# A change to a kernel

A Trainium2 kernel in raw Bass. Each change is traced through the code before it is run; then its result is given, and at the end why.

## The inputs

From the reference program:

~~~python
D_MODEL = 1024
BATCH = 1
SEQ = 256
DEPTH = 2
CHUNK = 64
Q_BLOCK = 128
HEAD_DIM = 64
FOX_HEADS = 8
FOX_DIM = FOX_HEADS * HEAD_DIM
GLA_HEADS = 4
GLA_DK = 64
GLA_DV = 128
GLA_QK = GLA_HEADS * GLA_DK
GLA_V = GLA_HEADS * GLA_DV
GLA_RANK = 16
GLA_TAU = 16.0
MIX_WIDTH = FOX_DIM + GLA_V
IN_COLS = 3 * FOX_DIM + FOX_HEADS + 2 * GLA_QK + 2 * GLA_V + GLA_RANK
S5_GROUP = 16
S5_GROUPS = D_MODEL // S5_GROUP
S5_STATE = 64
D_FF = 2816
N_EXPERTS = 8
TOP_K = 2
EXPERT_FF = 2816
N_EVEN = (DEPTH + 1) // 2
N_ODD = DEPTH // 2
EPS = 1e-6
N_MIXERS = 2
D_PLE = 256
RMS_EPS = 1e-6
SSD_EXPAND = 2
SSD_D_INNER = SSD_EXPAND * D_MODEL
SSD_HEAD_DIM = 64
SSD_HEADS = SSD_D_INNER // SSD_HEAD_DIM
SSD_GROUPS = 8
SSD_D_STATE = 128
SSD_CONV = 5
SSD_CHUNK = 128
SSD_BC = SSD_GROUPS * SSD_D_STATE
SSD_CONV_DIM = SSD_D_INNER + 4 * SSD_BC
SSD_IN_DIM = SSD_D_INNER + SSD_CONV_DIM + 2 * SSD_HEADS
GRID_W = 64
NA_HEAD_DIM = 64
NA_HEADS = D_MODEL // NA_HEAD_DIM
NA_WIN_ROWS = 8
def setup_inputs(seed=0):
    out = dict(first_inputs(seed))
    for name, value in second_inputs(seed + 1).items():
        if name != "x":
            out[name + "_2"] = value
    return out
def setup_inputs(seed=0):
    import zlib
    import numpy as np
    out = dict(_drawn_inputs(seed))
    spreads = {}
    factors = {'e_gla_b2': 8.0,
     'e_gla_norm': 3.807,
     'o_norm_mix': 6.099,
     'o_mod_mix_b': 3.305,
     'o_lam_re': 64.0,
     'o_log_dt': 2.887,
     'o_b_re': 3.283,
     'o_c_re': 2.778,
     'o_c_im': 3.23,
     'ffn1_norm_2': 4.876,
     'mix_norm_2': 2.843,
     'ffn2_norm_2': 7.508,
     'ple_norm_2': 58.613,
     'ple_post_norm_2': 44.857,
     'ssd_d_2': 64.0,
     'ssd_norm_2': 3.977,
     'na_q_norm_2': 28.363,
     'na_k_norm_2': 28.62,
     'na_rpb_2': 64.0,
     'ssd_conv_b_2': 5.815}
    for name, (base, spread) in spreads.items():
        noise = np.random.default_rng([zlib.crc32(name.encode()), seed]).standard_normal(out[name].shape)
        drawn = base * np.exp(spread * noise) if base else spread * noise
        out[name] = __import__('jax').numpy.asarray(drawn.astype(out[name].dtype))
    for name, factor in factors.items():
        out[name] = (out[name] * factor).astype(out[name].dtype)
    return out
~~~

## The kernel

This version passes the check below. Parts that the changes do not touch are left out, as marked.

~~~python
import math
from contextlib import ExitStack
import concourse.bass as bass
from concourse import mybir
F32 = mybir.dt.float32
F32R = mybir.dt.float32r
I32 = mybir.dt.int32
U32 = mybir.dt.uint32
ALU = mybir.AluOpType
ACT = mybir.ActivationFunctionType
P = 128
D = 1024
T = 256
FF = 2816
KD = D // P
KF = FF // P
COLS = 256
SETS = 3
GU_UNITS = FF // COLS
DN_UNITS = D // COLS
E_EXP = 8
# ... lines 22 to 28 stand in the diff
class Unit:
    def __init__(self, c, v=0):
        self.c, self.v, self.r = c, v, c % SETS
    def at(self, d):
        return self.v * SETS + (self.c + d)
    def full(self):
        return self.v * 16 + 16 * (self.c // SETS + 1)
class Tally:
    def __init__(self, sem):
        self.sem, self.n, self.v = sem, 0, 0
    def up(self, ins):
        ins.then_inc(self.sem, 1)
        self.n += 1
    def wait(self, eng):
        eng.wait_ge(self.sem, self.v + self.n)
def program(nc, A, out, stages=ORDER):
    base, n_units = {}, 0
    for name in stages:
        base[name] = n_units
        n_units += STAGE_UNITS[name]
    ctx = ExitStack()
    def sb(name, shape, dt=F32):
        return ctx.enter_context(nc.sbuf_tensor(name, shape, dt))
    def sb_both(name, shape):
        with nc.sbuf_tensor(name + "_r", shape, F32R) as rounded:
            pass
        return sb(name, shape), rounded
    def sem(name):
        return ctx.enter_context(nc.semaphore(name))
    ring, ring_r = sb_both("ring", [P, 2 * SETS, 11 * COLS])
    xT = sb("xT", [P, KD, T])
# ... lines 60 to 68 stand in the diff
    window = sb("window", [P, 64])
    parity = sb("parity", [P, 10])
    s5c = sb("s5c", [P, 4, 32])
# ... lines 72 to 81 left out
    ones = sb("ones", [P, T])
    mirror = sb("mirror", [P, P])
    halves = sb("halves", [P, P])
# ... lines 85 to 91 stand in the diff
    c_raw_cols = sb("c_raw_cols", [P, KD])
    csil = sb("csil", [P, KD])
    small = sb("small", [P, 128])
    banks = [ctx.enter_context(nc.psum_tensor(f"bank{i}", [P, 512], F32)) for i in range(8)]
    bank_sum, bank_x = banks[7], banks[6]
    slot_full = [sem(f"slot_full{i}") for i in range(2 * SETS)]
    unit_done = sem("unit_done")
    evac = sem("evac")
    silu_ready = sem("silu_ready")
    sq_ready, sum_ready, std_ready, h_ready = (sem(s) for s in ("sq_ready", "sum_ready", "std_ready", "h_ready"))
# ... lines 102 to 107 left out
    vec_tr = sem("vec_tr")
    vec_ready = sem("vec_ready")
# ... lines 110 to 116 stand in the diff
     b_zero, b_exp, c_exp, bc_tr, bc_cp) = (sem(n) for n in (
        "prm_in", "s5_dt", "s5_expo", "s5_mag", "s5_red", "s5_sin", "s5_rows", "s5_tr", "s5_cols", "range_ready",
        "sin_ready", "tab_ready", "raw_in", "b_zero", "b_exp", "c_exp", "bc_tr", "bc_cp"))
    bu_ready, bu_turned, turned, scanned, back_c, w_ready, w_used, y_ready, y_read, y_gelu, glu_sig = (
        sem(n) for n in ("bu_ready", "bu_turned", "turned", "scanned", "back_c", "w_ready", "w_used", "y_ready", "y_read",
                         "y_gelu", "glu_sig"))
# ... lines 123 to 133 left out
        sem(n) for n in ("rpb_in", "qk_raw", "qk_sq", "qk_sum", "qk_std", "qk_ready"))
# ... lines 135 to 143 left out
        sem(n) for n in ("gla_scores", "gla_masked", "gla_out", "gla_sq", "gla_sum", "gla_std", "gla_done"))
    score_ready, score_max, prob_exp, prob_ready, prob_tr, prob_cp, head_out, heads_read = (
        sem(n) for n in ("score_ready", "score_max", "prob_exp", "prob_ready", "prob_tr", "prob_cp", "head_out", "heads_read"))
    xg_low, hid_turned, hid_high, hid_low = (sem(n) for n in ("xg_low", "hid_turned", "hid_high", "hid_low"))
    w_high, w_low, h_high, h_low, act_high, act_low = (
        sem(n) for n in ("w_high", "w_low", "h_high", "h_low", "act_high", "act_low"))
    v_chain, a_chain, p_chain = sem("v_chain"), sem("a_chain"), sem("p_chain")
    def w3(name, *idx):
        a = A[name]
        for i in idx:
            a = a[i]
        return a.rearrange("(k p) m -> p k m", p=P)
# ... lines 156 to 198 left out
    def x_whole():
        head = {}
        at, now, nx, blocks = {}, (x_ready, 1), 1, KD - 2
        before = dict(even_in="em", even_ffn="ef", s5_in="om", moe="of", final="final", ffn1_0="ffn1_0", ssd_in="mix_0",
# ... lines 203 to 217 left out
    def slot(u, s, kk, rounded=False):
        return (ring_r if rounded else ring)[:, 2 * u.r + s, 0:kk * COLS].rearrange("p (k m) -> p k m", m=COLS)
    def repeat(eng, first, count, body, outer=0):
# ... lines 221 to 229 left out
    def area(first, n, width=T):
        return arena[:, first * T:(first + n) * T].rearrange("p (k t) -> p k t", t=width)
    has = lambda name: name in stages
# ... lines 233 to 236 left out
    DH = 64
    fox_q, fox_k, fox_v = area(0, 4), area(4, 4), area(8, 4, 2 * T)
    gla_q, gla_k, gla_v, gla_g = area(12, 2), area(14, 2), area(16, 4, 2 * T), area(20, 4)
    gla_b, gla_qd = area(24, 2), area(26, 2)
    gla_kd = area(28, 6)
    gla_a = area(34, 6, 3 * P)
    gla_o, gla_osq = area(40, 4), area(44, 4)
    gate_in, gate_low, soft = area(48, 3), area(51, 1), area(52, 3)
# ... lines 245 to 253 stand in the diff
            self.first, self.heads, self.q, self.k, self.v, self.out = first, heads, q, k, v, out
            self.widths, self.mask, self.bias = widths, mask, bias
        def part(self, h):
            return slice(DH * (h % 2), DH * (h % 2) + DH)
        def span(self, a):
            return slice(self.widths[0] * a, self.widths[0] * a + self.widths[a])
    FOX = Attention(0, 8, fox_q, fox_k, fox_v, lambda j: act[:, j, :], (P, T),
# ... lines 261 to 289 left out
    HIGH, LOW = slice(0, P), slice(P, T)
# ... lines 291 to 314 left out
    def gate_up_high(stage, u, s):
        last = (base[stage] + GU_UNITS - 1) % SETS
        return high_area((MOE_HIGH if stage == "moe" else 0) + 16 * ((u.r - last - 1) % SETS) + KD * s, KD)
    def down_high(i, s, stage=None):
        return high_area((MOE_HIGH if stage == "moe" else 0) + 24 * (i % 2) + 11 * s, 11)
    def slots_before(stage, i):
        if stage == "moe":
            return i * 2
        return (i + (SPLIT.index(stage) * STAGE_UNITS[stage] + (STAGE_UNITS["moe"] if has("moe") else 0))) * 2
    def next_unit(u):
# ... lines 325 to 334 stand in the diff
        def both(layer, u, i, *mod):
            early(*mod)
# ... lines 337 to 357 left out
    with nc.Block() as block:
        @block.sync
        def _(sp):
# ... lines 361 to 363 left out
            def load(u, s, src):
                kk, m = src.shape[1], src.shape[2]
                sp.dma_start(slot(u, s, kk)[:, :, 0:m], src).then_inc(slot_full[2 * u.r + s], 16)
# ... lines 367 to 378 left out
            def freed(u):
                if u.c >= SETS or not isinstance(u.v, int):
                    sp.wait_ge(unit_done, u.at(1 - SETS))
            def columns(stage, w, count=None, first=0):
                def body(u, i):
                    freed(u)
                    for s in range(2):
                        load(u, s, w[:, :, bass.ds(i * (2 * COLS) + s * COLS, COLS)])
                if stage == "mod_em":
                    for i in range(6):
                        if i == SETS:
                            small_loads()
                        body(Unit(i), i)
                    return
                repeat(sp, base[stage] + first, count or STAGE_UNITS[stage], body)
# ... lines 394 to 401 left out
            def even_ffn():
# ... lines 403 to 412 left out
            def ffn(stage, w_gate, w_up, w_down):
                def body(u, i):
                    freed(u)
                    for s, w in enumerate((w_gate, w_up)):
                        load(u, s, w[:, :, bass.ds(i * COLS, COLS)])
                repeat(sp, base[stage], GU_UNITS, body)
                rows_halved(base[stage] + GU_UNITS, w_down, DN_UNITS)
# ... lines 420 to 436 stand in the diff
                    even_ffn()
                if stage in ("s5_in", "s5_glu", "s5_out"):
                    columns(stage, w3(dict(s5_in="o_w_in", s5_glu="o_w_glu", s5_out="o_w_o")[stage], 0))
                if stage == "moe":
                    first = base[stage]
                    kinds = [A[n][0].rearrange("e (k p) m -> e p k m", p=P) for n in ("o_exp_gate", "o_exp_up", "o_exp_down")]
                    with sp.Fori(0, E_EXP) as e:
# ... lines 444 to 450 left out
                        for i in range(DN_UNITS):
                            u = Unit(first + GU_UNITS + i, e * 5)
                            freed(u)
                            sp.sem_inc(down_freed, 1)
# ... lines 455 to 482 left out
        def _(pool):
# ... lines 484 to 538 left out
            def s5_cosines():
                for c in range(NS // 4):
# ... lines 541 to 544 left out
                    nc.gpsimd.tensor_scalar(t, t, -2.0, 1.0, ALU.mult, ALU.add).then_inc(tab_ready, 1)
            def s5_main():
# ... lines 547 to 549 left out
                for i in range(NS + 1):
# ... lines 551 to 555 left out
                    if i >= 1:
# ... lines 557 to 563 left out
                        nc.gpsimd.tensor_tensor(u1[:, 1, :], u1[:, 1, :], u2[:, 0, :], ALU.add).then_inc(w_ready, 1)
            def ssd():
                for g in range(9):
# ... lines 567 to 572 left out
                    if g >= 1:
                        j = g - 1
# ... lines 575 to 600 stand in the diff
                    s5_cosines()
                if stage == "s5_in":
# ... lines 603 to 606 left out
        def _(pe):
# ... lines 608 to 624 left out
            def banks_free(u):
                if u.c >= SETS or not isinstance(u.v, int):
                    pe.wait_ge(evac, u.at(1 - SETS))
            def wide(u, kk, rhs, ready=None):
                banks_free(u)
                for s in range(2):
                    pe.wait_ge(slot_full[2 * u.r + s], u.full())
                    w = slot(u, s, kk)
                    for t in range(2):
                        for k in range(kk):
                            if ready and s == t == 0:
                                ready(k)
                            i = mm(banks[2 * u.r + s][:, t * T:(t + 1) * T], w[:, k, t * P:(t + 1) * P], rhs(k),
                                   start=(k == 0), stop=(k == kk - 1))
                i.then_inc(unit_done, 1)
            def tokens_first(u, kk, lhs, width=COLS):
                banks_free(u)
                for s in range(2):
                    pe.wait_ge(slot_full[2 * u.r + s], u.full())
                    for a in range(2):
                        for k in range(kk):
                            i = mm(banks[2 * u.r + s][:, a * COLS:(a + 1) * COLS], lhs(k, a), slot(u, s, kk)[:, k, :],
                                   start=(k == 0), stop=(k == kk - 1))
                i.then_inc(unit_done, 1)
            def deep(u, kk, rhs, ready=None):
# ... lines 650 to 659 left out
                i.then_inc(unit_done, 1)
            def norm(name):
# ... lines 662 to 666 left out
                i.then_inc(sum_ready, 1)
# ... lines 668 to 672 left out
            def mod_sums(u, parts, bank):
                for s in range(2):
                    for t in range(2):
                        i = mm(bank[:, 2 * s + t:2 * s + t + 1], parts[:, s, t * P:(t + 1) * P], ones[:, 0:1],
                               start=True, stop=True)
                i.then_inc(unit_done, 1)
            def mod_em():
                pe.wait_ge(x_ready, 1)
                for i in range(6):
                    u = Unit(base["mod_em"] + i)
                    banks_free(u)
# ... lines 684 to 700 stand in the diff
                mod_in_ffn(pe, first, lambda u, i: wide(u, KD, h, ready if u.c == first else None), modulation,
                           lambda u, i: deep(u, KF, lambda k: act[:, k, :], hidden if i == 0 else None))
            def ffn(stage, name):
# ... lines 704 to 717 left out
                def gate_up(u, i):
# ... lines 719 to 729 left out
                    ins.then_inc(unit_done, 1)
# ... lines 731 to 735 left out
                def down(i):
# ... lines 737 to 747 left out
                    ins.then_inc(unit_done, 1)
# ... lines 749 to 752 left out
            def attention(at, banks_ready):
# ... lines 754 to 764 left out
                def turn(h):
                    g = at.first + h
                    pe.wait_ge(prob_ready, g + 1)
                    if h >= 2:
                        pe.wait_ge(prob_cp, g - 1)
                    bank = banks[2 + h % 2]
                    for a in range(2):
# ... lines 772 to 778 stand in the diff
                    g = at.first + h
                    pe.wait_ge(prob_cp, g + 1)
                    if h >= 4 and h % 2 == 0:
                        pe.wait_ge(heads_read, g // 2 - 1)
                    bank = banks[4 + (h // 2) % 2]
                    late = P if at.widths[0] == P else 0
                    mm(bank[at.part(h), 0:T], at.v[:, 0, h * DH:(h + 1) * DH], probsT[:, h % 2, 0:T], start=True, stop=False)
# ... lines 786 to 800 stand in the diff
                ready = h_of("em")
                u = Unit(first)
                banks_free(u)
                for s, n in ((0, 8), (1, 16)):
                    pe.wait_ge(slot_full[2 * u.r + s], u.full())
                    for k in range(KD):
                        if s == 0:
                            ready(k)
# ... lines 809 to 826 stand in the diff
                    kd = gla_kd[:, 2 * (i % 3):2 * (i % 3) + 2, :]
                    for hd in range(4):
                        part = slice(DH * (hd % 2), DH * (hd % 2) + DH)
                        q = gla_qd[part, hd // 2, i * GB:(i + 1) * GB]
                        for s in range(2 if i >= NB // 2 else 1):
                            col = i * GB if s == 0 else T + i * GB - P
# ... lines 833 to 845 left out
                attention(FOX, lambda: pe.wait_ge(gla_done, 1))
                pe.wait_ge(heads_read, n_fox // 2)
            def s5_prep():
# ... lines 849 to 852 left out
            def s5_in():
# ... lines 854 to 1174 left out
        def _(se):
# ... lines 1176 to 1202 left out
            def even_ffn():
# ... lines 1204 to 1208 left out
            def ffn(stage, name):
# ... lines 1210 to 1213 left out
                def down(i):
                    u = Unit(first + GU_UNITS + i)
                    se.wait_ge(unit_done, u.at(-1))
                    for s in range(2):
                        high_part(u, s, 11, down_high(i, s))
                def hidden(u, i):
                    se.wait_ge(evac, u.at(1))
                    pair = act[:, 2 * i:2 * i + 2, :] if isinstance(i, int) else act[:, bass.ds(i * 2, 2), :]
                    high = act_hi[:, 2 * i:2 * i + 2, :] if isinstance(i, int) else act_hi[:, bass.ds(i * 2, 2), :]
                    activation(high, pair, ACT.Copy).then_inc(act_high, 1)
                def step(u, i):
                    if u.c == first + GU_UNITS - 1:
                        down(0)
                    else:
                        se.wait_ge(unit_done, u.at(2 - SETS))
# ... lines 1229 to 1233 left out
                for k in range(KD):
                    se.wait_ge(h_ready, KD * H_BEFORE[name] + k + 1)
                    activation(h_hi[:, k, :], hT[:, k, :], ACT.Copy).then_inc(h_high, 1)
# ... lines 1237 to 1241 left out
            def silu(u):
                se.wait_ge(unit_done, u.at(1))
                if u.c >= SETS or not isinstance(u.v, int):
                    se.wait_ge(evac, u.at(1 - SETS))
                activation(silu_g[:, u.r, :], banks[2 * u.r][:, :], ACT.Silu).then_inc(silu_ready, 1)
            def store(stage, i, dst, func=ACT.Copy, scale=1.0):
                u = Unit(base[stage] + i)
                se.wait_ge(unit_done, u.at(1))
                for s in range(2):
                    ins = activation(dst(s), banks[2 * u.r + s][:, :], func, scale=scale)
                ins.then_inc(evac, 1)
            def flat(t):
                return t.rearrange("p k t -> p (k t)")
            def by_half(v, s):
                return v[:, :, s * COLS:(s + 1) * COLS]
            def store_tokens(stage, i, v, col0=0):
                u = Unit(base[stage] + i)
                se.wait_ge(unit_done, u.at(1))
                for s in range(2):
                    ins = activation(v[:, :, col0 + s * COLS:col0 + (s + 1) * COLS],
                                     banks[2 * u.r + s][:, :].rearrange("p (a m) -> p a m", a=2), ACT.Copy)
                ins.then_inc(evac, 1)
            def softplus_of_minus_abs(x, p):
                tally.up(activation(x[1], x[0], ACT.Abs))
                tally.wait(se)
                tally.up(activation(x[1], x[1], ACT.Exp, scale=-1.0))
                tally.wait(se)
                activation(x[1], x[1], ACT.Ln, bias=ones[0:p, 0:1]).then_inc(soft_ready, 1)
            def attention(at):
                def exps(h):
# ... lines 1272 to 1278 stand in the diff
                    g = at.first + h
                    se.wait_ge(prob_tr, g + 1)
                    if h >= 2:
                        se.wait_ge(head_out, g - 1)
                    n = sum(at.widths)
                    activation(probsT[:, h % 2, 0:n], banks[2 + h % 2][:, 0:n], ACT.Copy).then_inc(prob_cp, 1)
# ... lines 1285 to 1297 stand in the diff
                se.wait_ge(cols_in, 16 * (len(COL_LOADS) + 3))
                u = Unit(base[st])
                se.wait_ge(unit_done, u.at(1))
                activation(gate_in[0:8, 2, :], banks[2 * u.r][0:8, 0:T], ACT.Identity, bias=small[0:8, FB_COL:FB_COL + 1])\
                    .then_inc(gate_x, 1)
# ... lines 1303 to 1322 stand in the diff
                    se.wait_ge(key_raw, i + 1)
                    w = P if i < NB // 2 else T
                    kd = gla_kd[:, 2 * (i % 3):2 * (i % 3) + 2, 0:w]
# ... lines 1326 to 1333 stand in the diff
                    se.wait_ge(gla_out, 2 * j + 2)
                    activation(flat(gla_osq[:, 2 * j:2 * j + 2, :]), banks[4 + j][:, :], ACT.Square).then_inc(gla_sq, 1)
# ... lines 1336 to 1340 left out
            def s5_prep():
                se.wait_ge(prm_in, 48)
                activation(prm(3, 2), prm(2, 2), ACT.Exp).then_inc(s5_dt, 1)
                se.wait_ge(s5_expo, 1)
                activation(prm(6), prm(7), ACT.Exp).then_inc(s5_mag, 1)
                se.wait_ge(s5_red, 1)
                activation(prm(8), prm(5), ACT.Sin)
                activation(prm(9), prm(5), ACT.Sin, scale=0.5).then_inc(s5_sin, 1)
            def s5_tables():
                for c in range(NS // 4):
# ... lines 1351 to 1354 left out
                    activation(r, r, ACT.Sin, scale=0.5).then_inc(sin_ready, 1)
            def s5_in():
# ... lines 1357 to 1374 left out
            def s5_glu():
# ... lines 1376 to 1381 left out
            def moe():
# ... lines 1383 to 1440 left out
                def hidden_high(u, i, e):
                    se.wait_ge(hid_turned, e * GU_UNITS + (i + 1))
                    dst = act_r[:, 2 * i:2 * i + 2, HIGH] if isinstance(i, int) else act_r[:, bass.ds(i * 2, 2), HIGH]
# ... lines 1444 to 1496 left out
            def na():
# ... lines 1498 to 1506 left out
                for c in range(4):
                    u = Unit(first + c)
                    dst = (na_q, na_k)[c // 2]
# ... lines 1510 to 1564 left out
        def _(ve):
# ... lines 1566 to 1592 left out
            def mod_products(u, parts, before):
                for s in range(2):
                    ve.wait_ge(slot_full[2 * u.r + s], u.full())
                for k in range(KD):
                    for s in range(2):
                        w, c = slot(u, s, KD)[:, k, :], csil[:, k:k + 1]
                        if k == 0:
                            ins = nc.vector.tensor_scalar(parts[:, s, :], w, c, None, ALU.mult)
                        else:
                            ve.wait_ge(mod_dve, before + (2 * (k - 1) + s + 1))
# ... lines 1603 to 1608 stand in the diff
                dst, bias = ((mods[:, m, col:col + 4], vc[:, 2, 24 * m + col:24 * m + col + 4]) if isinstance(i, int) else
                             (mods[:, m, bass.ds(col, 4)], vc[:, 2, bass.ds(col + 24 * m, 4)]))
# ... lines 1611 to 1617 stand in the diff
                ve.wait_ge(csil_ready, 1)
# ... lines 1619 to 1629 left out
            def even_ffn():
                norm("ef")
                first = base["even_ffn"]
                def gate_up(u, i):
                    ve.wait_ge(silu_ready, i + (silus[0] + 1))
# ... lines 1635 to 1641 stand in the diff
                    ve.wait_ge(unit_done, u.at(1))
                    add_to_x(u, i, lambda k: mods[:, 1, 16 + k:17 + k])
# ... lines 1644 to 1647 left out
            def add_to_x(u, i, gate):
                x = xT[:, 2 * i:2 * i + 2, :].rearrange("p k t -> p (k t)")
                if not callable(gate):
                    nc.vector.scalar_tensor_tensor(out=x, in0=banks[u.r * 2][:, :], scalar=gate, in1=x,
                                                   op0=ALU.mult, op1=ALU.add).then_inc(evac, 1)
# ... lines 1653 to 1657 left out
                ins.then_inc(evac, 1)
            def gate_times_up(u, i):
                nc.vector.tensor_tensor(act[:, bass.ds(i * 2, 2), :].rearrange("p k t -> p (k t)"), silu_g[:, u.r, :],
                                        banks[2 * u.r + 1][:, :], ALU.mult).then_inc(evac, 1)
            def low_part(u, s, kk, high, before):
                ve.wait_ge(w_high, before + (s + 1))
                nc.vector.tensor_tensor(slot(u, s, kk, rounded=True), slot(u, s, kk), as_f(high), ALU.subtract).then_inc(w_low, 1)
            def ffn(stage, name, gate):
# ... lines 1666 to 1696 left out
                for i in range(DN_UNITS):
# ... lines 1698 to 1700 left out
                    ve.wait_ge(unit_done, u.at(1))
                    add_to_x(u, i, gate)
            def like(t, mask):
                return t.rearrange("p (b c) -> p b c", c=64) if len(mask.shape) == 3 else t
            def attention(at):
# ... lines 1706 to 1716 stand in the diff
                    nc.vector.tensor_scalar(row_max[:, h % 2, :], row_max[:, h % 2, :], -1.0, None, ALU.mult).then_inc(score_max, 1)
                def divide(h):
                    ve.wait_ge(prob_exp, at.first + h + 1)
# ... lines 1720 to 1726 stand in the diff
                    if step < at.heads:
# ... lines 1728 to 1738 stand in the diff
                tally.wait(ve)
# ... lines 1740 to 1745 stand in the diff
                tally.wait(ve)
# ... lines 1747 to 1752 left out
                for j in range(2):
                    b = gla_b[:, j, :].rearrange("p (n t) -> p n t", t=GB)
                    tally.up(nc.vector.tensor_tensor(gla_qd[:, j, :].rearrange("p (n t) -> p n t", t=GB), b,
# ... lines 1756 to 1761 stand in the diff
                    w = P if i < NB // 2 else T
# ... lines 1763 to 1767 left out
                def key(i):
# ... lines 1769 to 1771 left out
                    nc.vector.tensor_tensor(kd, kd, gla_k[:, :, 0:w], ALU.mult).then_inc(key_ready, 1)
                for i in range(3):
                    raw(i)
# ... lines 1775 to 1780 stand in the diff
                        raw(i + 3)
# ... lines 1782 to 1793 left out
                nc.vector.tensor_tensor(act[:, 4:8, :], gla_o[:, :, :], gla_g[:, :, :], ALU.mult).then_inc(gla_done, 1)
                attention(FOX)
            def s5_prep():
# ... lines 1797 to 1841 left out
            def s5_in():
# ... lines 1843 to 1898 left out
            def s5_glu():
# ... lines 1900 to 2108 left out
            def na():
# ... lines 2110 to 2112 left out
                for c in range(4):
# ... lines 2114 to 2119 left out
                    nc.vector.scalar_tensor_tensor(out=t, in0=t, scalar=gain, in1=rs[:, :], op0=ALU.mult, op1=ALU.mult).then_inc(qk_ready, 1)
                attention(NA)
            def out_product(stage, gate):
                for i in range(STAGE_UNITS[stage]):
                    u = Unit(base[stage] + i)
                    ve.wait_ge(unit_done, u.at(1))
# ... lines 2126 to 2131 left out
                    ins.then_inc(evac, 1)
            def ple(stage):
# ... lines 2134 to 2145 left out
                nc.vector.tensor_tensor(xT[:, :, :], xT[:, :, :], act[:, 8:16, :], ALU.add).then_inc(x_ready, 1)
            for stage in stages:
# ... lines 2148 to 2154 stand in the diff
                if stage == "even_out":
                    out_product(stage, lambda m: mods[:, 0, 16 + m:17 + m])
# ... lines 2157 to 2170 left out
                if stage == "ssd_out":
                    for i in range(4):
                        u = Unit(base[stage] + i)
                        ve.wait_ge(unit_done, u.at(1))
# ... lines 2175 to 2207 left out
~~~

## The check

Each version is built for the chip and then run in the instruction-level simulator with its race detector on. The run must end, and the outputs must be finite and agree with the reference within bounds. A version can fail by a data race, a semaphore race, a deadlock, NaN or inf, wrong values, a read of memory that it has not written, or a refusal by the build. The simulator fills memory that was never written with NaN and refuses most reads of bytes that still belong to an earlier tile.

## Change 1, to the kernel above

~~~diff
--- before.py
+++ after.py
@@ -22,7 +22,7 @@
 EPS = 1e-6
 NEG = -1e30
 STAGE_UNITS = dict(
-    mod_em=6, even_in=7, mod_ef=6, s5_prep=0, even_out=2, even_ffn=15 + 12, s5_tab=0, s5_in=2, s5_glu=2, s5_out=2,
+    mod_em=6, even_in=13, mod_ef=0, s5_prep=0, even_out=2, even_ffn=15 + 12, s5_tab=0, s5_in=2, s5_glu=2, s5_out=2,
     moe=15 * E_EXP, final=0, ffn1_0=15, ssd_in=17, ssd_out=4, ffn2_0=15, ple_0=4, ffn1_1=15, na_in=6, na_out=2,
     ffn2_1=15, ple_1=4)
 ORDER = list(STAGE_UNITS)
@@ -60,9 +60,9 @@
     hT, hT_r = sb_both("hT", [P, KD, T])
     sq, sq_r = sb_both("sq", [P, KD, T])
     act, act_r = sb_both("act", [P, KF, T])
-    store_area, store_area_r = sb_both("store_area", [P, 72 * T])
-    arena = store_area[:, 0:64 * T]
-    ptmp, rs = store_area[:, 64 * T:68 * T], store_area[:, 68 * T:72 * T]
+    store_area, store_area_r = sb_both("store_area", [P, 85 * T])
+    arena = store_area[:, 0:77 * T]
+    rs, ptmp = store_area[:, 77 * T:81 * T], store_area[:, 81 * T:85 * T]
     silu_g = sb("silu_g", [P, SETS, 2 * T])
     gla_w2 = sb("gla_w2", [16, T])
     ramp = sb("ramp", [P, T])
@@ -85,7 +85,7 @@
     causal = sb("causal", [P, 3, P])
     upper = sb("upper", [P, 3, P])
     lower = sb("lower", [P, 3, P])
-    vrows = sb("vrows", [P, 5, P])
+    vrows = store_area[:, 72 * T:72 * T + 5 * P].rearrange("p (t q) -> p t q", q=P)
     vc = sb("vc", [P, 5, P])
     mods = sb("mods", [P, 4, 24])
     gains = sb("gains", [P, 4, KD])
@@ -110,7 +110,6 @@
     csil_ready = sem("csil_ready")
     mod_ready = sem("mod_ready")
     mod_dve = sem("mod_dve")
-    mod_pool = sem("mod_pool")
     out_tr, out_cp, out_done = sem("out_tr"), sem("out_cp"), sem("out_done")
     cols_in = sem("cols_in")
     (prm_in, s5_dt, s5_expo, s5_mag, s5_red, s5_sin, s5_rows, s5_tr, s5_cols, range_ready, sin_ready, tab_ready, raw_in,
@@ -245,9 +244,11 @@
     fox_cum = area(55, 1)
     EVEN = [(1536, 8, 3080, 16), (1544, COLS, 1800, COLS), (2056, COLS, 2312, COLS), (0, COLS, 256, COLS),
             (512, COLS, 768, COLS), (1024, COLS, 1280, COLS), (2568, COLS, 2824, COLS)]
+    MIX_AT, EF_AT = (0, 1, 3, 5, 7, 9, 11), (2, 4, 6, 8, 10, 12)
     GB = 32
     NB = T // GB
-    probs, probsT = area(56, 4, 2 * T), area(60, 4, 2 * T)
+    PROBS = 4
+    probs, probsT = area(64, 8, 2 * T), area(60, 4, 2 * T)
     p_tok, pT = act[:, 16:18, :], act[:, 18:20, :]
     class Attention:
         def __init__(self, first, heads, q, k, v, out, widths, mask, bias):
@@ -325,10 +326,7 @@
         return Unit(u.c + 1, u.v)
     MOD_STEPS = 2 * KD
     em_parts = lambda i: area(2 * i, 2)
-    ef_parts = lambda i: sq[:, 2 * (i % 4):2 * (i % 4) + 2, :]
     ffn_mod_parts = lambda i: sq[:, 2 * i:2 * i + 2, :]
-    EF_AT = {1: 0, 2: 1, 3: 2, 6: 3, 7: 4, 8: 5}
-    ef_bank = lambda i: (bank_x, bank_sum)[i % 2]
     def mod_weights(name):
         return A[name][0].rearrange("(p k) m -> p k m", p=P)
     def mod_in_ffn(eng, first, gate_up, modulation, down, early=lambda *a: None):
@@ -420,17 +418,24 @@
             def ffn2(stage, name, i):
                 gu = w3(f"{name}_w_gu_2", i)
                 ffn(stage, gu[:, :, 0:FF], gu[:, :, FF:2 * FF], w3(f"{name}_w_down_2", i))
-            MODW = dict(mod_em="e_mod_mix_w", mod_ef="e_mod_ffn_w")
-            for stage in stages:
-                if stage in MODW:
-                    columns(stage, mod_weights(MODW[stage]))
-                if stage == "even_in":
-                    w = w3("e_w_in", 0)
-                    for i, (c0, n0, c1, n1) in enumerate(EVEN):
-                        u = Unit(base[stage] + i)
-                        freed(u)
+            def even_in():
+                w, mod = w3("e_w_in", 0), mod_weights("e_mod_ffn_w")
+                for at in range(STAGE_UNITS["even_in"]):
+                    u = Unit(base["even_in"] + at)
+                    freed(u)
+                    if at in MIX_AT:
+                        c0, n0, c1, n1 = EVEN[MIX_AT.index(at)]
                         load(u, 0, w[:, :, c0:c0 + n0])
                         load(u, 1, w[:, :, c1:c1 + n1])
+                    else:
+                        col = EF_AT.index(at) * 2 * COLS
+                        for s in range(2):
+                            load(u, s, mod[:, :, col + s * COLS:col + (s + 1) * COLS])
+            for stage in stages:
+                if stage == "mod_em":
+                    columns(stage, mod_weights("e_mod_mix_w"))
+                if stage == "even_in":
+                    even_in()
                 if stage == "even_out":
                     columns(stage, w3("e_w_o", 0))
                 if stage == "even_ffn":
@@ -575,26 +580,7 @@
                         pool.wait_ge(pair_read, 2 * j + 2)
                         y = arena[:, 2 * j * T:(2 * j + 2) * T].rearrange("p (k t) -> p k t", t=T)
                         nc.gpsimd.tensor_tensor(y, y, act[:, 2 * j:2 * j + 2, :], ALU.mult).then_inc(y_gated, 1)
-            def mod_ef():
-                for i in range(6):
-                    u = Unit(base["mod_ef"] + i)
-                    if i == 0:
-                        pool.wait_ge(sum_ready, 1)
-                    if i >= 4:
-                        pool.wait_ge(unit_done, base["mod_ef"] + i - 3)
-                    for s in range(2):
-                        w = slot(u, s, KD)
-                        pool.wait_ge(slot_full[2 * u.r + s], u.full())
-                        tally.up(nc.gpsimd.tensor_tensor(w, w, csil[:, :].rearrange("p (k m) -> p k m", m=1).to_broadcast([P, KD, COLS]),
-                                                         ALU.mult))
-                        for n in (4, 2):
-                            tally.wait(pool)
-                            tally.up(nc.gpsimd.tensor_tensor(w[:, 0:n, :], w[:, 0:n, :], w[:, n:2 * n, :], ALU.add))
-                        tally.wait(pool)
-                        nc.gpsimd.tensor_tensor(ef_parts(i)[:, s, :], w[:, 0, :], w[:, 1, :], ALU.add).then_inc(mod_pool, 1)
             for stage in stages:
-                if stage == "mod_ef":
-                    mod_ef()
                 if stage == "s5_prep":
                     s5_angles()
                 if stage == "s5_tab":
@@ -684,17 +670,21 @@
                     pe.wait_ge(mod_dve, MOD_STEPS * (i + 1))
                     mod_sums(u, em_parts(i), banks[2 * u.r])
             def mod_ef(i):
-                u = Unit(base["mod_ef"] + i)
-                pe.wait_ge(mod_pool, 2 * (i + 1))
-                pe.wait_ge(evac, base["mod_ef"] + max(i - 1, 0))
-                mod_sums(u, ef_parts(i), ef_bank(i))
+                u = Unit(base["even_in"] + EF_AT[i])
+                pe.wait_ge(mod_dve, 6 * MOD_STEPS + KD * (i + 1))
+                w = ring[:, 2 * u.r:2 * u.r + 2, 0:COLS]
+                for s in range(2):
+                    for t in range(2):
+                        col = 4 * i + 2 * s + t
+                        ins = mm(bank_sum[:, col:col + 1], w[:, s, t * P:(t + 1) * P], ones[:, 0:1], start=True, stop=True)
+                ins.then_inc(unit_done, 1)
             def even_ffn():
                 norm("ef")
                 first = base["even_ffn"]
                 ready = h_of("ef")
                 def modulation(u, which, i, place):
                     banks_free(u)
-                    pe.wait_ge(mod_dve, (i + (6 * which + 7)) * MOD_STEPS)
+                    pe.wait_ge(mod_dve, (i + (6 * which + 7)) * MOD_STEPS + 6 * KD)
                     mod_sums(u, ffn_mod_parts(place), banks[2 * u.r])
                 def hidden(k):
                     pe.wait_ge(evac, first + max(k // 2 * 2, 1))
@@ -772,7 +762,7 @@
                         for b in range(at.widths[a] // P):
                             col = b * T + a * P - (P if b == 1 and at.widths[0] == P else 0)
                             i = nc.tensor.transpose(bank[:, col:col + P],
-                                                    probs[:, h % 2, at.widths[0] * a + b * P:at.widths[0] * a + (b + 1) * P],
+                                                    probs[:, h % PROBS, at.widths[0] * a + b * P:at.widths[0] * a + (b + 1) * P],
                                                     ident[:, :])
                     i.then_inc(prob_tr, 1)
                 def outputs(h):
@@ -786,15 +776,13 @@
                     mm(bank[at.part(h), late:T], at.v[:, 1, h * DH:(h + 1) * DH], probsT[:, h % 2, T:2 * T - late],
                        start=False, stop=True).then_inc(head_out, 1)
                 banks_ready()
-                for step in range(at.heads + 2):
+                for step in range(at.heads + 3):
                     if step < at.heads:
                         scores(step)
-                    if 0 <= step - 1 < at.heads:
-                        turn(step - 1)
-                    if step >= 2:
-                        outputs(step - 2)
-                    if at is FOX and has("mod_ef") and step in EF_AT:
-                        mod_ef(EF_AT[step])
+                    if 0 <= step - 2 < at.heads:
+                        turn(step - 2)
+                    if step >= 3:
+                        outputs(step - 3)
             def even_mixer():
                 norm("em")
                 first = base["even_in"]
@@ -809,18 +797,24 @@
                         i = mm(banks[2 * u.r + s][0:n, 0:T], slot(u, s, KD)[:, k, 0:n], h(k), start=(k == 0), stop=(k == KD - 1))
                 i.then_inc(unit_done, 1)
                 by_token = lambda k, a: hT[:, k, a * P:(a + 1) * P]
-                wide(Unit(first + 1), KD, h)
-                tokens_first(Unit(first + 2), KD, by_token)
+                wide(Unit(first + MIX_AT[1]), KD, h)
+                mod_ef(0)
+                tokens_first(Unit(first + MIX_AT[2]), KD, by_token)
                 pe.wait_ge(evac, first + 1)
                 pe.wait_ge(cols_in, 16 * (len(COL_LOADS) + 3))
                 for j in range(2):
                     i = mm(bank_x[:, j * T:(j + 1) * T], gla_w2[:, j * P:(j + 1) * P], soft[0:16, 2, :], start=True, stop=True)
                 i.then_inc(decay_ps, 1)
-                wide(Unit(first + 3), KD, h)
-                wide(Unit(first + 4), KD, h)
-                tokens_first(Unit(first + 5), KD, by_token)
-                wide(Unit(first + 6), KD, h)
-                pe.wait_ge(evac, first + 7)
+                mod_ef(1)
+                wide(Unit(first + MIX_AT[3]), KD, h)
+                mod_ef(2)
+                wide(Unit(first + MIX_AT[4]), KD, h)
+                mod_ef(3)
+                tokens_first(Unit(first + MIX_AT[5]), KD, by_token)
+                mod_ef(4)
+                wide(Unit(first + MIX_AT[6]), KD, h)
+                mod_ef(5)
+                pe.wait_ge(evac, first + MIX_AT[6] + 1)
                 pe.wait_ge(query_ready, 1)
                 for i in range(NB):
                     pe.wait_ge(key_ready, i + 1)
@@ -1272,7 +1266,7 @@
                     g = at.first + h
                     se.wait_ge(score_max, g + 1)
                     for a in range(2):
-                        ins = activation(probs[:, h % 2, at.span(a)], probs[:, h % 2, at.span(a)], ACT.Exp,
+                        ins = activation(probs[:, h % PROBS, at.span(a)], probs[:, h % PROBS, at.span(a)], ACT.Exp,
                                          bias=row_max[:, h % 2, a:a + 1], accum_out=row_sum[:, h % 2, a:a + 1])
                     ins.then_inc(prob_exp, 1)
                 def copy(h):
@@ -1285,13 +1279,13 @@
                 def read(j):
                     se.wait_ge(head_out, at.first + 2 * j + 2)
                     activation(at.out(j), banks[4 + j % 2][:, 0:T], ACT.Copy).then_inc(heads_read, 1)
-                for step in range(at.heads + 3):
+                for step in range(at.heads + 4):
                     if step < at.heads:
                         exps(step)
-                    if 0 <= step - 1 < at.heads:
-                        copy(step - 1)
-                    if step >= 4 and step % 2 == 0:
-                        read(step // 2 - 2)
+                    if 0 <= step - 2 < at.heads:
+                        copy(step - 2)
+                    if step >= 5 and step % 2 == 1:
+                        read((step - 5) // 2)
             def even_mixer():
                 norm("em")
                 st = "even_in"
@@ -1303,20 +1297,24 @@
                 activation(soft[0:16, 2, :], banks[2 * u.r + 1][0:16, 0:T], ACT.Copy).then_inc(evac, 1)
                 se.wait_ge(gate_x, 1)
                 softplus_of_minus_abs((gate_in[0:8, 2, :], gate_low[0:8, 0, :]), 8)
-                store(st, 1, lambda s: flat(gla_q if s == 0 else gla_k))
-                store_tokens(st, 2, gla_v)
+                store(st, MIX_AT[1], lambda s: flat(gla_q if s == 0 else gla_k))
+                se.sem_inc(evac, 1)
+                store_tokens(st, MIX_AT[2], gla_v)
+                se.sem_inc(evac, 1)
                 se.wait_ge(decay_ps, 1)
                 for j in range(2):
                     tally.up(activation(gate_in[:, j, :], bank_x[:, j * T:(j + 1) * T], ACT.Identity, bias=vcol("e_gla_b2", j)))
                 tally.wait(se)
-                se.wait_ge(evac, base[st] + 3)
+                se.wait_ge(evac, base[st] + MIX_AT[2] + 1)
                 nc.scalar.activation(soft[:, 0:2, :], gate_in[:, 0:2, :], ACT.Abs).then_inc(decay_x, 1)
                 se.wait_ge(decay_x, 1)
                 tally.up(activation(soft[:, 0:2, :], soft[:, 0:2, :], ACT.Exp, scale=-1.0))
                 tally.wait(se)
                 activation(soft[:, 0:2, :], soft[:, 0:2, :], ACT.Ln, bias=ones[:, 0:1]).then_inc(soft_ready, 1)
-                store(st, 3, lambda s: flat(fox_q[:, 2 * s:2 * s + 2, :]), scale=DH ** -0.5)
-                store(st, 4, lambda s: flat(fox_k[:, 2 * s:2 * s + 2, :]))
+                store(st, MIX_AT[3], lambda s: flat(fox_q[:, 2 * s:2 * s + 2, :]), scale=DH ** -0.5)
+                se.sem_inc(evac, 1)
+                store(st, MIX_AT[4], lambda s: flat(fox_k[:, 2 * s:2 * s + 2, :]))
+                se.sem_inc(evac, 1)
                 se.wait_ge(query_raw, 1)
                 activation(gla_qd[:, :, :], gla_qd[:, :, :], ACT.Exp, scale=1.0 / 16.0).then_inc(query_exp, 1)
                 def key(i):
@@ -1326,8 +1324,10 @@
                     activation(kd, kd, ACT.Exp, scale=-1.0 / 16.0).then_inc(key_exp, 1)
                 for i in range(3):
                     key(i)
-                store_tokens(st, 5, fox_v)
-                store(st, 6, lambda s: flat(gla_g[:, 2 * s:2 * s + 2, :]), ACT.Silu)
+                store_tokens(st, MIX_AT[5], fox_v)
+                se.sem_inc(evac, 1)
+                store(st, MIX_AT[6], lambda s: flat(gla_g[:, 2 * s:2 * s + 2, :]), ACT.Silu)
+                se.sem_inc(evac, 1)
                 for i in range(3, NB):
                     key(i)
                 for j in range(2):
@@ -1603,6 +1603,15 @@
                             ins = nc.vector.scalar_tensor_tensor(out=parts[:, s, :], in0=w, scalar=c, in1=parts[:, s, :],
                                                                  op0=ALU.mult, op1=ALU.add)
                         ins.then_inc(mod_dve, 1)
+            def products_in_place(u, before):
+                for s in range(2):
+                    ve.wait_ge(slot_full[2 * u.r + s], u.full())
+                w = lambda k: ring[:, 2 * u.r:2 * u.r + 2, k * COLS:(k + 1) * COLS]
+                nc.vector.tensor_scalar(w(0), w(0), csil[:, 0:1], None, ALU.mult).then_inc(mod_dve, 1)
+                for k in range(1, KD):
+                    ve.wait_ge(mod_dve, before + k)
+                    nc.vector.scalar_tensor_tensor(out=w(0), in0=w(k), scalar=csil[:, k:k + 1], in1=w(0),
+                                                   op0=ALU.mult, op1=ALU.add).then_inc(mod_dve, 1)
             def mod_out(u, m, i, bank):
                 ve.wait_ge(unit_done, u.at(1))
                 col = i * 4
@@ -1611,7 +1620,8 @@
                 nc.vector.tensor_tensor(dst, bank[:, 0:4], bias, ALU.add).then_inc(evac, 1)
             def mod_gain(m, last):
                 name = ("e_norm_mix", "e_norm_ffn", "o_norm_mix", "o_norm_ffn")[m]
-                ve.wait_ge(evac, last + 1)
+                if last is not None:
+                    ve.wait_ge(evac, last + 1)
                 nc.vector.scalar_tensor_tensor(out=gains[:, m, :], in0=mods[:, m, KD:2 * KD], scalar=1.0,
                                                in1=vcol(name, 0, KD), op0=ALU.add, op1=ALU.mult).then_inc(mod_ready, 1)
             def mod_em():
@@ -1635,7 +1645,7 @@
                     gate_times_up(u, i)
                 def products(u, which, i, place):
                     ve.wait_ge(unit_done, u.at(1 - 2 * SETS))
-                    mod_products(u, ffn_mod_parts(place), (i + (6 * which + 6)) * MOD_STEPS)
+                    mod_products(u, ffn_mod_parts(place), (i + (6 * which + 6)) * MOD_STEPS + 6 * KD)
                 def modulation(u, which, i, place):
                     mod_out(u, 2 + which, i, banks[2 * u.r])
                 def down(u, i):
@@ -1706,11 +1716,11 @@
                 def maxima(h):
                     g = at.first + h
                     ve.wait_ge(score_ready, g + 1)
-                    if h >= 2:
-                        ve.wait_ge(prob_tr, g - 1)
+                    if h >= PROBS:
+                        ve.wait_ge(prob_tr, g - PROBS + 1)
                     for a in range(2):
                         tally.up(nc.vector.tensor_tensor_reduce(
-                            out=like(probs[:, h % 2, at.span(a)], at.mask(h, a)), in0=like(banks[h % 2][:, at.span(a)], at.mask(h, a)),
+                            out=like(probs[:, h % PROBS, at.span(a)], at.mask(h, a)), in0=like(banks[h % 2][:, at.span(a)], at.mask(h, a)),
                             in1=at.mask(h, a), scale=1.0,
                             scalar=-3e38, op0=ALU.add, op1=ALU.max, accum_out=row_max[:, h % 2, a:a + 1]))
                     tally.wait(ve)
@@ -1720,7 +1730,7 @@
                     tally.up(nc.vector.reciprocal(row_inv[:, h % 2, :], row_sum[:, h % 2, :]))
                     tally.wait(ve)
                     for a in range(2):
-                        ins = nc.vector.tensor_scalar(probs[:, h % 2, at.span(a)], probs[:, h % 2, at.span(a)],
+                        ins = nc.vector.tensor_scalar(probs[:, h % PROBS, at.span(a)], probs[:, h % PROBS, at.span(a)],
                                                       row_inv[:, h % 2, a:a + 1], None, ALU.mult)
                     ins.then_inc(prob_ready, 1)
                 for step in range(at.heads + 1):
@@ -1728,11 +1738,11 @@
                         maxima(step)
                     if step >= 1:
                         divide(step - 1)
-                    if at is FOX and has("mod_ef") and step in EF_AT:
-                        i = EF_AT[step]
-                        mod_out(Unit(base["mod_ef"] + i), 1, i, ef_bank(i))
             def even_mixer():
                 norm("em")
+                def products(i):
+                    products_in_place(Unit(base["even_in"] + EF_AT[i]), 6 * MOD_STEPS + KD * i)
+                products(0)
                 ve.wait_ge(soft_ready, 1)
                 x = gate_in[0:8, 2, :]
                 tally.up(nc.vector.tensor_scalar(x, x, 0.0, None, ALU.min))
@@ -1740,6 +1750,7 @@
                 tally.up(nc.vector.tensor_tensor(x, x, gate_low[0:8, 0, :], ALU.subtract))
                 tally.wait(ve)
                 tally.up(nc.vector.tensor_tensor_scan(fox_cum[0:8, 0, :], ones[0:8, :], x, 0.0, ALU.mult, ALU.subtract))
+                products(1)
                 ve.wait_ge(soft_ready, 2)
                 x = gate_in[:, 0:2, :]
                 tally.up(nc.vector.tensor_scalar(x, x, 0.0, None, ALU.min))
@@ -1756,6 +1767,8 @@
                                                      b[:, :, GB // 2 - 1:GB // 2].to_broadcast([P, NB, GB]), ALU.subtract))
                 tally.wait(ve)
                 nc.vector.tensor_scalar(gla_qd[:, :, :], gla_qd[:, :, :], -FLOOR, None, ALU.min).then_inc(query_raw, 1)
+                products(2)
+                products(3)
                 def raw(i):
                     if i >= 3:
                         ve.wait_ge(key_used, i - 2)
@@ -1775,6 +1788,11 @@
                 ve.wait_ge(query_exp, 1)
                 nc.vector.scalar_tensor_tensor(out=gla_qd[:, :, :], in0=gla_qd[:, :, :], scalar=DH ** -0.5, in1=gla_q[:, :, :],
                                                op0=ALU.mult, op1=ALU.mult).then_inc(query_ready, 1)
+                products(4)
+                products(5)
+                ve.wait_ge(unit_done, base["even_in"] + STAGE_UNITS["even_in"])
+                tally.up(nc.vector.tensor_tensor(mods[:, 1, :], bank_sum[:, 0:24], vc[:, 2, 24:48], ALU.add))
+                tally.wait(ve)
                 for i in range(NB):
                     key(i)
                     if i + 3 < NB:
@@ -2148,7 +2166,7 @@
                 if stage == "mod_em":
                     mod_em()
                 if stage == "mod_ef":
-                    mod_gain(1, base["mod_ef"] + 5)
+                    mod_gain(1, None)
                 if stage == "even_in":
                     ve.wait_ge(mod_ready, 1)
                     even_mixer()
~~~

### Trace

1. Hunks in order.
- `even_in=13, mod_ef=0`: unit bases.
- `store_area` 72T to 85T, `arena` 77T; `rs`/`ptmp` at 77T and 81T.
- `vrows` becomes a view at 72T.
- `mod_pool` removed.
- `MIX_AT`/`EF_AT`; `PROBS = 4`; `probs` at area(64, 8).
- `ef_parts`, `ef_bank` removed.
- sp: `even_in()` interleaves 7 mixer and 6 modulation loads.
- Pool: `mod_ef` removed.
- PE: `mod_ef(i)` reads the ring and writes `bank_sum`; `mod_dve` waits gain 6*KD; attention lags one more step.
- ACT: indices `h % PROBS`, reads on odd steps, `se.sem_inc(evac, 1)` six times.
- DVE: `products_in_place`, one final `mods[:, 1, :]` add, `maxima` wait, `mod_gain(1, None)`.

2. Unit numbering. `mod_em` takes c=0..5, so `even_in` starts at 6 and ends at 18. The old total was 6+7+6=19 and the new one is 6+13+0=19, so `even_out` keeps base 19 and every later ring index is unchanged.

PE issues local units 0,1,EF2,3,(decay),EF4,5,EF6,7,EF8,9,EF10,11,EF12. Each has one `unit_done`, in numeric order, matching the sp order.

3. `mod_dve`. mod_em gives 6*16=96. Each `products_in_place` gives 1+7=8. PE waits 96+8(i+1): 104 for i=0, 128 for i=3, 144 for i=5. Inside, `before + k` for k=1 is 97 after the first increment, so each in-place read of `w(0)` waits for its writer. Later FFN waits add 48, on both PE and DVE. Counts agree.

4. Could the new DVE work deadlock?
- products(0) needs unit c=8 loaded; `freed` waits unit_done 6, met by mod_em.
- products(1) needs c=10; it waits 8, local unit 1, whose bank wait precedes any EF unit.
- `soft_ready` 2 needs `decay_ps`, issued on PE before `mod_ef(1)`.
- products(2) needs c=12: unit_done 10, local unit 3.
- products(3) needs c=14: unit_done 12, local unit 5, whose `banks_free` is evac 9 = unit 0, store 1 and its extra increment. ACT reaches these without needing products(2).
- products(4), c=16, needs unit_done 14 (local 7), whose evac 11 comes from store 3 and its increment.
- products(5), c=18, needs unit_done 16 (local 9), whose evac 13 comes from store 5 and its increment.
- The final DVE wait is unit_done 19, reached after local 11 (evac 15) and EF12.

No later DVE item feeds any of those, so no cycle is found.

5. `evac`. Each mixer store gives one, and the six `sem_inc` stand for EF units, which use no unit bank. End value 6+13=19, as `even_out` assumes. The suspicion is order: the PSUM page says a sequencer semaphore operation can fire before an earlier engine instruction completes.

`se.wait_ge(evac, base[st] + MIX_AT[2] + 1)` asks for 10. Unit 0, store 1 and increment 1 make 9; the tenth can be store 3 or the increment behind it, but the `tally.wait(se)` just before this wait already shows both done. The final `pe.wait_ge(evac, first + MIX_AT[6] + 1)` asks 18 and could be met by the twelfth unit's increment instead of store 11.

What would be wrong if so? At 10, ACT next reads `gate_in`, ordered by `tally.wait(se)`. At 18, PE's FOX reads need units 5, 7 and 9, older on ACT's strict FIFO, and `banks[4..5]` reuse comes after `gla_out` traffic. The data stays ordered as far as the printed lines reach, but the ambiguity of the count remains open as a semaphore race if the detector treats `sem_inc` as unordered with the store.

6. In-place ring products. `w(k)` spans both slots of `u.r`: `2*u.r:2*u.r+2`, column k*256, which is the layout `slot` gives. Both `slot_full` waits are present. sp overwrites the slots only after `unit_done` of that unit, and PE's read follows all eight products. All operands are SBUF fp32 on DVE and start at partition 0.

7. `bank_sum`. Column 4i+2s+t covers 0..23 and lands in `mods[:, 1, col]`, with bias `vc[:, 2, 24:48]`, the old `24 * m + col`. Each matmul is a complete group, so a cleared `has_written` bit harms nothing. The norm's use of this bank ends before `h_ready`, which PE has consumed by then. DVE reads it after unit_done 19, followed by `tally.wait`, and only then runs `key(i)`; PE's GLA work waits `key_ready`. So a later reuse of `bank_sum` in left-out GLA lines follows the read. `mod_gain(1, None)` runs after that same `tally.wait` on the same engine.

8. Attention, 8 heads. `maxima(4)` rewrites probs 0 after `prob_tr` >= first+1, head 0 transposed. `row_max` still has two slots: `maxima(h)` follows `divide(h-2)` and `divide(h-2)` waits `prob_exp`, so the old bias has been read. `row_sum` is rewritten by exps(h) only after `score_max`, behind the reciprocal of h-2.

PE step 4: scores(4), turn(2), outputs(1). ACT step 5: exps(5), copy(3), read(0), needing head_out 2 from PE step 4. outputs(4) at PE step 7 needs one `heads_read`, already reachable. Last ACT step 11 gives read(3); with 16 heads step 19 gives read(7). The skew closes without a cycle.

9. Memory overlap. probs covers 64T to 72T, vrows 72T to 74.5T, rs and ptmp start at 77T; probsT stays at 60T to 64T. `vrows` is loaded under the same name. The left-out `high_area` lines cannot be checked for a hard-coded limit.

10. Space, bytes per partition. ring 67584, xT 8192, hT 8192, sq 8192, act 22528, store_area 87040, silu_g 6144, gla_w2 1024, ramp 1024: 209920. window, parity, s5c: 808. ones 1024, mirror 512, halves 512, three masks 4608, vc 2560, mods and gains 512, c_raw_cols, csil and small 576. Total 221032, plus what the left-out lines allocate.

The old printed total is 10752 less, 210280. The SBUF page gives 224 KiB = 229376 active and about 208 KiB = 212992 when the descriptor scratch is reserved. The new sum fits the first with 8344 to spare and exceeds the second. Which limit the build applies is not fixed by the printed lines. This risk cannot be closed.

11. Weighing. Counts, bank reuse, in-place products and pipeline skew all close. Two risks remain: a refusal for space, met first if it holds, and the unordered `sem_inc` on `evac`. The riskiest new access is the shared `bank_sum` read, closed by `ve.wait_ge(unit_done, base["even_in"] + STAGE_UNITS["even_in"])` and the `tally.wait(ve)` after it. The forecast is a narrow pass.

Verdict before the run: it passes the check (chance of passing: 54 in 100).

### Result

The version failed with a semaphore race.

~~~text
SemaphoreRace: Activation (I-10718) increments semaphore 107:evac from 10 to 11 and is not ordered after PE (I-1739)'s wait for it >= 9, which can be met by Activation (I-10713) (incremented it to 8) and also by this update: on hardware the wait may pass after either.
~~~

## Trying a fix

Step 5 found it: I-10718 is the `se.sem_inc` behind `store_tokens(st, MIX_AT[2], gla_v)`, 10 to 11; I-10713 is store 1's increment to 8; PE I-1739's wait for 9 is `banks_free` of local unit 5. All six increments must ride on ACT engine instructions; both store halves supply them.

~~~diff
--- before.py
+++ after.py
@@ -815,5 +815,5 @@
                 wide(Unit(first + MIX_AT[6]), KD, h)
                 mod_ef(5)
-                pe.wait_ge(evac, first + MIX_AT[6] + 1)
+                pe.wait_ge(evac, first + MIX_AT[6] + 2)
                 pe.wait_ge(query_ready, 1)
                 for i in range(NB):
@@ -1244,5 +1244,6 @@
                 for s in range(2):
                     ins = activation(dst(s), banks[2 * u.r + s][:, :], func, scale=scale)
-                ins.then_inc(evac, 1)
+                    if s == 1 or stage == "even_in":
+                        ins.then_inc(evac, 1)
             def flat(t):
                 return t.rearrange("p k t -> p (k t)")
@@ -1255,5 +1256,6 @@
                     ins = activation(v[:, :, col0 + s * COLS:col0 + (s + 1) * COLS],
                                      banks[2 * u.r + s][:, :].rearrange("p (a m) -> p a m", a=2), ACT.Copy)
-                ins.then_inc(evac, 1)
+                    if s == 1 or stage == "even_in":
+                        ins.then_inc(evac, 1)
             def softplus_of_minus_abs(x, p):
                 tally.up(activation(x[1], x[0], ACT.Abs))
@@ -1299,12 +1301,10 @@
                 softplus_of_minus_abs((gate_in[0:8, 2, :], gate_low[0:8, 0, :]), 8)
                 store(st, MIX_AT[1], lambda s: flat(gla_q if s == 0 else gla_k))
-                se.sem_inc(evac, 1)
                 store_tokens(st, MIX_AT[2], gla_v)
-                se.sem_inc(evac, 1)
                 se.wait_ge(decay_ps, 1)
                 for j in range(2):
                     tally.up(activation(gate_in[:, j, :], bank_x[:, j * T:(j + 1) * T], ACT.Identity, bias=vcol("e_gla_b2", j)))
                 tally.wait(se)
-                se.wait_ge(evac, base[st] + MIX_AT[2] + 1)
+                se.wait_ge(evac, base[st] + MIX_AT[2] + 2)
                 nc.scalar.activation(soft[:, 0:2, :], gate_in[:, 0:2, :], ACT.Abs).then_inc(decay_x, 1)
                 se.wait_ge(decay_x, 1)
@@ -1313,7 +1313,5 @@
                 activation(soft[:, 0:2, :], soft[:, 0:2, :], ACT.Ln, bias=ones[:, 0:1]).then_inc(soft_ready, 1)
                 store(st, MIX_AT[3], lambda s: flat(fox_q[:, 2 * s:2 * s + 2, :]), scale=DH ** -0.5)
-                se.sem_inc(evac, 1)
                 store(st, MIX_AT[4], lambda s: flat(fox_k[:, 2 * s:2 * s + 2, :]))
-                se.sem_inc(evac, 1)
                 se.wait_ge(query_raw, 1)
                 activation(gla_qd[:, :, :], gla_qd[:, :, :], ACT.Exp, scale=1.0 / 16.0).then_inc(query_exp, 1)
@@ -1326,7 +1324,5 @@
                     key(i)
                 store_tokens(st, MIX_AT[5], fox_v)
-                se.sem_inc(evac, 1)
                 store(st, MIX_AT[6], lambda s: flat(gla_g[:, 2 * s:2 * s + 2, :]), ACT.Silu)
-                se.sem_inc(evac, 1)
                 for i in range(3, NB):
                     key(i)
~~~

Every increment of `evac` in `even_in` now completes in ACT's order, so a later one follows those that a wait counted. Totals stay: 7 after unit 0, then two per store, 19 at the end. The waits of `banks_free` for 7, 9, 11, 13 and 15 fall after unit 0 or after whole stores, and the waits for 10 and 18 become 11 and 19. A left-out wait on an even count, or a second fault behind this one, is the remaining risk; a pass is likelier. Chance of passing: 77 in 100.

The patched version passed the check.

The run confirms that engine-attached increments clear the race; the patched version was not run on a chip. The patch cures the fault and gives up no part of the change. "All six increments must ride on ACT engine instructions" is too strong: an ACT wait on `evac` for the preceding store before each `se.sem_inc` would also order it. The moved waits, 11 and 19, were not tested alone.

## Why change 1 failed

An increment that a wait did not count is safe if ordered after the wait or after the increments that it counted. By the Trainium skill's PSUM page, a sequencer semaphore operation follows only dispatch, while an engine-attached increment fires on completion. Before the change, each mixer store carried its own increment.

On a chip the count is truly ambiguous, but the named wait guards banks 4 and 5, emptied by evac 6. The wait for 18 is weaker: the last `sem_inc` can meet it while store 11 still reads those banks. Harm there is not run, and depends on omitted lines.

The trace in hindsight. Step 5 found the mechanism, then left it open without following it to the wait that fails. It tested only the waits for 10 and 18 and argued that the data stays ordered; a semaphore race turns on the order of the increments against the wait and against those it counted, so that argument could not close it, and step 11 ranked it below a pass.

Step 4 had the reported wait in hand, "`banks_free` is evac 9 = unit 0, store 1 and its extra increment", and checked it only for deadlock. Counting 7 plus the two printed `sem_inc`s gives 9 without store 1, which was visible before the run.

Step 5's claim that the reuse of banks 4 and 5 is safe because it "comes after `gla_out` traffic" is also unsound: the GLA outputs themselves sit in `banks[4 + j]`, and store 11 of unit 17 reads banks 4 and 5. Step 11's statement that counts and bank reuse "all close" was therefore not shown for bank reuse, and for the counts it was false.

The space doubt of step 10 did not come true; the version built, and the patched version passed with the same allocations.

To carry over. When a change pads a shared count with standalone `sem_inc`s behind engine instructions, check for each wait whether those sequencer increments can bring the count to its value while a completion increment that the wait counts is still pending.
